# A change to a kernel

A Trainium2 kernel in raw Bass. Each change is traced through the code before it is run; then its result is given, and at the end why.

## The inputs

From the reference program:

~~~python
D_MODEL = 1024
BATCH = 1
SEQ = 256
DEPTH = 1
DEC_BATCH = 8
DEC_SEQ = 8
PAST_LEN = 2048
PAGE_SIZE = 128
MIX_WIDTH = D_MODEL
POOL_WIDTH = MIX_WIDTH // 2
POOL_WINDOWS = (2, 4, 8, 16)
POOL_GROUPS = len(POOL_WINDOWS)
POOL_GROUP_DIM = POOL_WIDTH // POOL_GROUPS
POOL_MAX = max(POOL_WINDOWS)
DN_WIDTH = MIX_WIDTH - POOL_WIDTH
DN_HEAD_DIM = 128
DN_HEADS = DN_WIDTH // DN_HEAD_DIM
CONV_W = 4
DN_CHUNK = 64
IN_WIDTH = POOL_WIDTH + 4 * DN_WIDTH + 2 * DN_HEADS
N_EXPERTS = 32
TOP_K = 4
D_FF = D_MODEL
SWIGLU_LIMIT = 7.0
SWIGLU_ALPHA = 1.702
MOE_BLOCK = 128
PLE_DIM = 256
NORM_EPS = 1e-6
kernel_name = "hybrid_pool_gdn_moe_ple_step"
~~~

The reference program's inputs, by name, type and shape:

~~~text
x_prompt: float32 [1, 256, 1024]
x_sample: float32 [8, 8, 1024]
state_pool: float32 [1, 8, 15, 512]
state_conv: float32 [1, 8, 3, 1536]
state_ssm: float32 [1, 8, 4, 128, 128]
p_prompt: float32 [1, 1, 256, 256]
p_sample: float32 [1, 8, 8, 256]
ln_mix: float32 [1, 1024]
w_in: float32 [1, 1024, 2568]
pool_w: float32 [1, 4, 128, 128]
pool_scale: float32 [1, 512]
conv_w: float32 [1, 4, 1536]
a_log: float32 [1, 4]
dt_bias: float32 [1, 4]
dn_norm: float32 [1, 128]
w_out: float32 [1, 1024, 1024]
ln_moe: float32 [1, 1024]
router_w: float32 [1, 1024, 32]
router_b: float32 [1, 32]
w_gate: float32 [1, 32, 1024, 1024]
b_gate: float32 [1, 32, 1024]
w_up: float32 [1, 32, 1024, 1024]
b_up: float32 [1, 32, 1024]
w_down: float32 [1, 32, 1024, 1024]
b_down: float32 [1, 32, 1024]
ln_ple: float32 [1, 1024]
w_ple_gate: float32 [1, 1024, 1024]
w_ple: float32 [1, 256, 1024]
final_norm: float32 [1024]
~~~

## The kernel

This version passes the check below. Parts that the changes do not touch are left out, as marked.

~~~python
from contextlib import ExitStack
import concourse.bass as bass
from concourse import mybir
F32 = mybir.dt.float32
I32 = mybir.dt.int32
BF16 = mybir.dt.bfloat16
ALU = mybir.AluOpType
ACT = mybir.ActivationFunctionType
AX_X = mybir.AxisListType.X
P = 128
D_MODEL = 1024
KT = D_MODEL // P
SEQ = 256
DB, DS = 8, 8
NSAMP = DB * DS
# ... lines 16 to 21 left out
PH = max(WINDOWS) - 1
HEADS = 4
CONV = 4
CH = CONV - 1
QKV_T = 3 * HEADS
IN_W = POOL_W + 4 * HEADS * P + 2 * HEADS
NB_IN = 5
E = 32
# ... lines 30 to 35 left out
CAP = 64
PAIRS = E // 2
TURNS = PAIRS // 2
MID = TURNS // 2
EPAD = E + 2
RING = 8
SLOT = 4096
CPM = 4
RPP = 4
CPP = 3 * CPM
NCH = PAIRS * CPP
TURN = 2 * CPP
# ... lines 48 to 51 left out
WIDE = 96
# ... lines 53 to 55 left out
IN_ORDER = [2, 1, 3, 0, 4]
# ... lines 57 to 63 left out
def aux_use(pair_half, k, first):
    return 13 * pair_half + k - (6 if first else 0)
def chain(eng, own):
    counts = {}
    def step(ins, s=None, value=None):
        s = own if s is None else s
        counts[s.name] = counts.get(s.name, 0) + 1
        ins.then_inc(s, 1)
        eng.wait_ge(s, counts[s.name] if value is None else value)
    return step
def trunk_kernel(nc, d, o):
    with ExitStack() as ctx:
        def sb(name, shape, dt=F32):
            return ctx.enter_context(nc.sbuf_tensor(name, shape, dt))
        def sem(name):
            return ctx.enter_context(nc.semaphore(name))
        ring = sb("ring", [P, RING, SLOT])
        X = sb("x_resid", [P, NT * D_MODEL])
        H = sb("h_region", [P, QKV_T * T])
        HT = sb("ht_region", [P, KT * T])
        Q = sb("q_region", [P, QKV_T * QEW])
# ... lines 85 to 96 left out
        wrout = sb("wrout", [P, KT, E])
# ... lines 98 to 111 left out
        epsb = sb("epsb", [P, 2])
# ... lines 113 to 122 left out
        hT = HT[:, :].rearrange("p (k t) -> p k t", k=KT)
# ... lines 124 to 127 left out
        wtail = Z[:, 1736:1992].rearrange("p (k c) -> p k c", k=KT)
# ... lines 129 to 151 left out
        oss = sm(150, 4)
# ... lines 153 to 156 left out
        poolw = ring[:, 5, 0:512].rearrange("p (g d) -> p g d", g=PG)
        clast = ring[:, 5, 512:512 + QKV_T * DB * CH].rearrange("p (c r) -> p c r", c=QKV_T)
        ulast = ring[:, 5, 800:800 + PG * NSAMP].rearrange("p (c r) -> p c r", c=PG)
# ... lines 160 to 170 left out
        scratch = [quads(X[:, :], P), quads(ring[:, 0, :], P), quads(hmid[:, :].bitcast(F32), NSAMP)]
# ... lines 172 to 178 left out
        oN = [scratch[0][5], scratch[1][5],
              ring[0:NSAMP, 0, 3072:3584].rearrange("p (h d) -> p h d", h=HEADS)]
        qS2 = ring[0:NSAMP, 0, 3584:4096].rearrange("p (h d) -> p h d", h=HEADS)
        s0 = ring[:, 7, :].rearrange("p (b h e) -> p b h e", b=DB, h=HEADS)
        tilepart = [(causal, ones, 0, P), (causal, ones, P, P), (segcausal, seg, SEQ, NSAMP)]
        st_conv = ring[0:DB * CH, 7, 0:QKV_T * P]
        st_pool = ring[0:DB * PH, 7, 1536:2048]
        vrows = ring[0:77, 7, 2048:2176]
        lnrows = ring[0:KT // RPP, 7, 2176:2176 + RPP * P]
        outrow = ring[:, 6, :]
        order = wrout[:, 0:2, :].rearrange("p k e -> p (k e)").bitcast(I32)[:, 0:EPAD]
        xg = HT[:, 0:1024]
        xgT = HT[:, 1024:2048].rearrange("p (k s) -> p k s", k=KT)
        ind = HT[0:3 * E, 2048:2176].bitcast(BF16).rearrange("p (b s) -> p b s", b=2)
        gbuf, ubuf, sbuf_, hidf = (Q[:, i * 1024:(i + 1) * 1024] for i in range(4))
        hidT = hidf.rearrange("p (k s) -> p k s", k=KT)
# ... lines 195 to 206 left out
        bias_w = ring[:, 6, 0:768].rearrange("p (m f) -> p m f", m=3)
        bias_p = [ring[:, 6, 768 + i * 384:1152 + i * 384].bitcast(BF16).rearrange("p (m f) -> p m f", m=3) for i in range(3)]
# ... lines 209 to 228 left out
        first = Q[:, 3512:3544]
        ordf = Q[:, 3544:3544 + EPAD]
        wple = ring[:, 0, 0:2048].rearrange("p (k f) -> p k f", k=2)
        pin = ring[:, 1, 0:768].rearrange("p (t f) -> p t f", t=NT)
        pT = ring[:, 1, 1024:1024 + 2 * T].rearrange("p (k t) -> p k t", k=2)
        wpg = ring[:, 2:4, :].rearrange("p s (k f) -> p (s k) f", k=4)
        ppb = ring[:, 4, 0:3072].rearrange("p (t f) -> p t f", t=NT)
        sg3 = Q[:, 0:3072].rearrange("p (t f) -> p t f", t=NT)
        fnb = ring[:, 1, 2048:3072]
        vecs_in = sem("vecs_in")
        lnmix_in = sem("lnmix_in")
        x_in = [sem(f"x_in{t}") for t in range(NT)]
        win_in = [sem(f"win_in{b}") for b in range(NB_IN)]
        wtail_in = sem("wtail_in")
        smalls_in = sem("smalls_in")
        hist_in = sem("hist_in")
        wout_in = sem("wout_in")
        s0_in = sem("s0_in")
        xagain_in = [sem(f"xagain_in{t}") for t in range(NT)]
        bias_in = sem("bias_in")
        bias_split = sem("bias_split")
        bias_ready = sem("bias_ready")
        wrout_in = sem("wrout_in")
        h3_zero = sem("h3_zero")
        h_gathered = sem("h_gathered")
        hi_cast = sem("hi_cast")
        mid_cast = sem("mid_cast")
        rest = sem("rest")
        low = sem("low")
        s0_scaled = sem("s0_scaled")
        chunk_in = [sem(f"chunk_in{c}") for c in range(TURN)]
        ovch_in = [sem(f"ovch_in{c}") for c in range(OV_CHUNKS)]
        wpg_in = sem("wpg_in")
# ... lines 262 to 267 stand in the diff
        ov_used = sem("ov_used")
        ov_filled = [sem(f"ov_filled{b}") for b in range(2)]
        ov_drained = [sem(f"ov_drained{b}") for b in range(2)]
        win_used = sem("win_used")
        filled = [sem(f"filled{b}") for b in range(8)]
        drained = [sem(f"drained{b}") for b in range(8)]
        consts = sem("consts")
        h_ready = sem("h_ready")
        ext_zero = sem("ext_zero")
        acc_ready = sem("acc_ready")
        ct_ready = sem("ct_ready")
        sq_ready = sem("sq_ready")
        sq_used = sem("sq_used")
        kq_rows = sem("kq_rows")
        kq_packed = sem("kq_packed")
        d_ready = sem("d_ready")
        v_step = sem("v_step")
        a_step = sem("a_step")
        g_step = sem("g_step")
        v_mark = sem("v_mark")
        a_mark = sem("a_mark")
        VM = {n: i + 1 for i, n in enumerate(
            ["bat", "ba", "sp_in", "g", "gcs", "nkq", "tok"] + [f"diff{t}" for t in range(NT)] + [f"U{t}" for t in range(NT)]
            + ["kd", "kS2", "os0", "rs0", "os2", "rs2", "os1", "rs1", "x20", "S2", "x22", "S0", "r0", "r2", "sel0", "m80", "x21a", "sse", "sel2", "m82",
               "x21b", "ssel02", "r1", "sel1", "m81", "ssel1", "sgat", "table"]
            + [f"moe{t}" for t in range(NT)] + [f"h3{t}" for t in range(NT)]
# ... lines 294 to 333 left out
        for n in (["vecA"] + [f"hT{t}{hf}" for t in range(NT) for hf in range(2)]
                  + ["pr8", "vec", "sc", "sp", "pr9", "ba", "pr10", "pr11", "bar", "pr4", "pr5", "pr6", "pr7",
                     "pr12", "nkq", "pr13", "pr14", "pr15", "gcs", "egs", "pr0", "tok", "pr1", "pr2", "pr3"]
                  + [f"{m}{t}" for t in range(NT) for m in ("G", "kk", "qk")]
# ... lines 338 to 384 left out
        chunk_src = {"g": d["w_gate"][0], "u": d["w_up"][0], "d": d["w_down"][0]}
        def load_chunk(eng, c, pair_experts, s):
            cc = c % CPP
            r = cc % CPM // 2 * RPP * P
            w = chunk_src["gud"[cc // CPM]][bass.ds(pair_experts[cc % 2], 1)]
            eng.dma_start(slot(c), w[:, r:r + RPP * P, :].rearrange("a (p k) f -> p (a k) f", p=P)).then_inc(s, 16)
        def slot(c):
            return ring[:, c % RING, :].rearrange("p (k f) -> p k f", k=RPP)
        def load_half(eng, c, pair_experts, part, s):
            cc = c % CPP
            r = cc % CPM // 2 * RPP * P
            w = chunk_src["gud"[cc // CPM]][bass.ds(pair_experts[cc % 2], 1)]
            rows = w[:, r:r + RPP * P, :].rearrange("a (p k) f -> p (a k) f", p=P)
            eng.dma_start(slot(c)[:, 2 * part:2 * part + 2], rows[:, 2 * part:2 * part + 2]).then_inc(s, 16)
        def ov_chunk(e, c):
            w = chunk_src["gud"[c // 2]][bass.ds(e, 1)]
            r = (c % 2) * 4 * P
            return w[:, r:r + 4 * P, :].rearrange("a (p k) f -> p (a k) f", p=P)
        def aux_base(b, first):
            return base[b] if first else base[b] - 3
        block = ctx.enter_context(nc.Block())
        @block.sync
        def _(sp):
            for t, (t0, n) in enumerate(TILES):
                src = d["x_prompt"][0, t0:t0 + n] if t < 2 else d["x_sample"].rearrange("b s d -> (b s) d")
                sp.dma_start(x3[0:n, t, :], src).then_inc(x_in[t], 16)
            def load_win(i):
                b = IN_ORDER[i]
# ... lines 413 to 419 stand in the diff
                sp.dma_start(vrows[r:r + k, :], d[n][0].rearrange("(k p) -> k p", p=P)).then_inc(vecs_in, 16)
                r += k
            sp.dma_start(vrows[r:r + CONV * QKV_T, :],
                         d["conv_w"][0].rearrange("j (c p) -> (j c) p", p=P)).then_inc(vecs_in, 16)
            sp.dma_start(lnrows, d["ln_moe"][0].rearrange("(c w) -> c w", w=RPP * P)).then_inc(vecs_in, 16)
            sp.dma_start(st_conv, d["state_conv"][0].rearrange("b r c -> (b r) c")).then_inc(hist_in, 16)
            sp.dma_start(st_pool, d["state_pool"][0].rearrange("b r c -> (b r) c")).then_inc(hist_in, 16)
            for m, n in enumerate(("b_gate", "b_up", "b_down")):
                sp.dma_start(bias_w[:, m, :], d[n][0].rearrange("e (q f) -> (e q) f", q=4)).then_inc(bias_in, 16)
            sp.wait_ge(small_zero, 1)
            sp.dma_start(wtail[:, :, 0:8], d["w_in"][0, :, NB_IN * 512:IN_W].rearrange("(k p) c -> p k c", p=P)
                         ).then_inc(wtail_in, 16)
            sp.dma_start(alog, d["a_log"][0:1, :].broadcast_to([P, HEADS])).then_inc(smalls_in, 16)
            sp.dma_start(dtb, d["dt_bias"][0:1, :].broadcast_to([P, HEADS])).then_inc(smalls_in, 16)
            sp.dma_start(brow[:, :], d["router_b"][0:1, :].broadcast_to([P, E])).then_inc(smalls_in, 16)
            for i in range(1, NB_IN):
                load_win(i)
            sp.wait_ge(bias_split, 1)
            for i in range(3):
                for q in range(4):
                    sp.dma_start(bias3[i * E:(i + 1) * E, :].rearrange("e (m q f) -> e m q f", m=3, q=4)[:, :, q],
                                 bias_p[i][q::4]).then_inc(bias_ready, 16)
            sp.dma_start(wrout[:, :, :], d["router_w"][0].rearrange("(k p) e -> p k e", p=P)).then_inc(wrout_in, 16)
            sp.dma_start(poolw, d["pool_w"][0].rearrange("g c e -> c g e")).then_inc(poolw_in, 16)
            is_drained(sp, "vecA"), is_drained(sp, "vec"), is_drained(sp, "sc"), is_drained(sp, "sp")
            sp.dma_start(s0, d["state_ssm"][0].rearrange("b h d e -> d b h e")).then_inc(s0_in, 16)
            for c in range(1, 5):
                sp.wait_ge(win_used, c + 1)
                load_chunk(sp, c, (0, 1), chunk_in[c])
# ... lines 449 to 456 left out
            sp.dma_start(ring[:, 5, :].rearrange("p (k f) -> p k f", k=4),
                         d["w_out"][0, 0:512].rearrange("(k p) f -> p k f", p=P)).then_inc(wout_in, 16)
            sp.wait_ge(hist_stored, 16 * 4)
            sp.dma_start(ring[:, 6, :].rearrange("p (k f) -> p k f", k=4),
# ... lines 461 to 463 left out
                t0, n = TILES[t]
                src = d["x_prompt"][0, t0:t0 + n] if t < 2 else d["x_sample"].rearrange("b s d -> (b s) d")
                sp.dma_start(x3[0:n, t, :], src).then_inc(xagain_in[t], 16)
            is_drained(sp, "oT2"), is_drained(sp, "oT1")
            load_chunk(sp, 0, (0, 1), chunk_in[0])
            sp.wait_ge(s0_stored, 16)
            load_chunk(sp, 7, (0, 1), chunk_in[7])
            is_filled(sp, "op11")
            load_chunk(sp, 5, (0, 1), chunk_in[5])
            load_chunk(sp, 6, (0, 1), chunk_in[6])
            def experts_of(pair):
                return [sp.value_load(order[0:1, bass.ds(pair * 2 + a_, 1)], min_val=0, max_val=E - 1) for a_ in range(2)]
            def pair_loads(turn, half):
                es = experts_of(turn * 2 + half)
                for c in range(CPP):
                    cc = half * CPP + c
                    sp.wait_ge(chunk_used, turn * (2 * TURN) + used(cc - RING))
                    load_chunk(sp, cc, es, chunk_in[cc])
            def turn_loads(lo, hi):
                with sp.Fori(lo, hi - 1) as i:
                    pair_loads(i, 1)
                    pair_loads(i + 1, 0)
                if hi < TURNS:
                    pair_loads(hi - 1, 1)
                    return
# ... lines 489 to 507 stand in the diff
            sp.nop().then_inc(ov_used, OV_CHUNKS)
            n_ov = sp.value_load(ov_n[0:1, 0:1], min_val=0, max_val=OV_MAX)
            def overflow_block(j):
                e = sp.value_load(ov_e[0:1, bass.ds(j, 1)], min_val=0, max_val=E - 1)
                for c in range(OV_CHUNKS):
                    sp.wait_ge(chunk_used, 2 * MID * TURN + used(c - RING))
                    sp.wait_ge(ov_used, j * OV_CHUNKS + c + 1)
                    sp.dma_start(ring[:, c, :].rearrange("p (k f) -> p k f", k=RPP), ov_chunk(e, c)
                                 ).then_inc(ovch_in[c], 16)
            with sp.If(n_ov > 0):
                with sp.Fori(0, OV_MAX) as j:
                    with sp.If(j < n_ov):
                        overflow_block(j)
            es = experts_of(2 * MID)
            for c in range(RING):
                sp.wait_ge(chunk_used, 2 * MID * TURN + used(c - RING))
                if c < OV_CHUNKS:
                    sp.wait_ge(ov_used, n_ov * OV_CHUNKS + (c + 1))
                    sp.nop().then_inc(slot_back, 1)
                load_chunk(sp, c, es, chunk_in[c])
            for c in range(RING, CPP):
                sp.wait_ge(chunk_used, 2 * MID * TURN + used(c - RING))
                load_chunk(sp, c, es, chunk_in[c])
            turn_loads(MID, TURNS)
            sp.wait_ge(chunk_used, 2 * (NCH - CPM))
# ... lines 533 to 543 left out
            for hf, name in enumerate(("yout2a", "yout2")):
                sp.wait_ge(v_mark, VM[name])
                cs = slice(hf * 512, (hf + 1) * 512)
# ... lines 547 to 551 left out
        def _(pool):
            step = chain(pool, g_step)
            g = nc.gpsimd
            step(g.memset(epsb[:, 0:1], EPS))
            step(g.memset(epsb[:, 1:2], float(P) * EPS))
# ... lines 557 to 591 left out
            for part in range(3):
                rows = slice(part * E, (part + 1) * E)
                step(g.tensor_copy(ident3[rows, :], ident[rows, part * E:part * E + EPAD]))
# ... lines 595 to 638 left out
        def _(act):
# ... lines 640 to 644 left out
            act.dma_start(vrows[0:KT, :], d["ln_mix"][0].rearrange("(k p) -> k p", p=P)).then_inc(lnmix_in, 16)
            act.wait_ge(small_zero, 1)
            step(a.activation(oss[:, 1:2], small[:, 0:1], ACT.Sqrt))
            copy(vecs[:, 0:KT], bank("vecA")[:, 0:KT], "vecA")
            for t, (t0, n) in enumerate(TILES):
# ... lines 650 to 652 left out
                step(a.activation(rstd[0:n, t:t + 1], ss[0:n, t:t + 1], ACT.Sqrt, bias=epsb[0:n, 0:1]), a_mark, AM[f"ssa{t}"])
            copy(vecs[:, KT:85], bank("vec")[:, KT:85], "vec")
# ... lines 655 to 664 left out
                step(ins, dsem("sp") if c == PG - 1 else None, uses["sp"][1] + 1)
# ... lines 666 to 672 left out
            def evacuate(c):
# ... lines 674 to 679 left out
                v, cc, hist = (ue, c, PH) if c < 4 else (qe, c - 4, CH)
                step(a.activation(prompt_cols(v, cc, hist), src[:, 0:SEQ], ACT.Copy))
                step(a.activation(sample_cols(v, cc, hist), src[:, SEQ:T].rearrange("p (b s) -> p b s", b=DB),
                                  ACT.Copy), dsem(name), uses[name][1] + 1)
            for c in (8, 9, 10, 11, 4, 5, 6, 7):
# ... lines 685 to 687 left out
                if c == 4:
# ... lines 689 to 694 left out
                    step(a.activation(tmp12[:, :, :], tmp12[:, :, :], ACT.Ln, bias=1.0), a_mark, AM["lg"])
# ... lines 696 to 721 left out
            step(a.activation(oss[:, 1:2], epsb[:, 0:1], ACT.Exp))
# ... lines 723 to 759 left out
            step(a.activation(oss[:, 1:2], epsb[:, 0:1], ACT.Sqrt))
# ... lines 761 to 782 left out
            step(a.activation(rstd[:, 0:1], ss[:, 0:1], ACT.Sqrt, bias=epsb[:, 0:1]), a_mark, AM["ss20"])
# ... lines 784 to 792 left out
            step(a.activation(rstd[0:NSAMP, 2:3], ss[0:NSAMP, 2:3], ACT.Sqrt, bias=epsb[0:NSAMP, 0:1]), a_mark, AM["ss22"])
            copy(hT[:, :, SEQ:T], bank("rT2").rearrange("p (k t) -> p k t", k=KT), "rT2")
# ... lines 795 to 801 left out
            step(a.activation(rstd[:, 1:2], ss[:, 1:2], ACT.Sqrt, bias=ssb), a_mark, AM["ss21b"])
# ... lines 803 to 809 left out
            def turn_body(i, first=False, last=False):
                for half in range(2):
                    final = last and half == 1
# ... lines 813 to 815 left out
                    def aux(k, out, width=512):
                        l = aux_use(half, k, first)
                        b, m = 6 + l % 2, l // 2
                        done = aux_base(b, first) + 1 + m + i * 13
                        act.wait_ge(filled[b], done)
                        lstep(a.activation(out, PS[:, b, 0:width], ACT.Copy), drained[b], done)
                    act.wait_ge(g_act, i * 2 + half + 2)
                    lstep(a.activation(sbuf_, gbuf, ACT.Sigmoid, scale=ALPHA), sig_act, i * 2 + half + 1)
                    if not final:
                        aux(6, xg[:, 0:512])
                        aux(7, xg[:, 512:1024])
                        aux(8, SgT[1 - half].rearrange("p t s -> p (t s)"), 384)
                    for hf in range(2):
                        cs = slice(hf * 512, (hf + 1) * 512)
                        if final:
# ... lines 831 to 833 left out
                    act.wait_ge(chunk_used, i * (2 * TURN) + 2 * (half + 1) * CPP)
                    lstep(a.activation(ybuf, PS[:, 4:6, :].rearrange("p b f -> p (b f)"), ACT.Copy),
                          y_act, i * 2 + half + 2)
# ... lines 837 to 846 left out
            turn_body(0, first=True)
# ... lines 848 to 850 left out
            def overflow_block(j):
# ... lines 852 to 861 left out
                a.activation(sbuf_, gbuf, ACT.Sigmoid, scale=ALPHA).then_inc(ovs_act, 1)
# ... lines 863 to 869 left out
                ovaux(9, xg[:, 512:1024], PS[:, 7, :])
                ovaux(18, SgT[0][:, 0:2, :], PS[:, 6, 0:256].rearrange("p (t s) -> p t s", t=2))
                ovaux(19, SgT[0][:, 2, :], PS[:, 7, 0:128], last=True)
            with act.If(n_ov > 0):
                with act.Fori(0, OV_MAX) as j:
                    with act.If(j < n_ov):
                        overflow_block(j)
            turns(MID, TURNS - 1)
            turn_body(TURNS - 1, last=True)
            copy(pT[:, 0, :], bank("pT0")[:, 0:T], "pT0")
            copy(pT[:, 1, :], bank("pT1")[:, 0:T], "pT1")
            for t, (t0, n) in enumerate(TILES):
                act.wait_ge(v_mark, VM[f"moe{t}"])
                step(a.activation(h3[0:n, t, :], x3[0:n, t, :], ACT.Square, scale=ROOT_D, accum_out=ss[0:n, t:t + 1]))
                step(a.activation(rstd[0:n, t:t + 1], ss[0:n, t:t + 1], ACT.Sqrt, bias=epsb[0:n, 0:1]),
                     a_mark, AM[f"ss3{t}"])
            for t in range(2):
                for hf in range(2):
                    copy(ppb[:, t, hf * 512:(hf + 1) * 512], bank(f"pp{t}{hf}"), f"pp{t}{hf}")
            copy(ppb[:, 2, 0:512], bank("pp20"), "pp20")
            for t in range(2):
                for hf in range(2):
                    nm = f"pg{t}{hf}"
                    is_filled(act, nm)
                    step(a.activation(sg3[:, t, hf * 512:(hf + 1) * 512], bank(nm), ACT.Sigmoid), dsem(nm), uses[nm][1] + 1)
# ... lines 895 to 900 stand in the diff
            act.wait_ge(v_mark, VM["y2a"])
            step(a.activation(h3[0:NSAMP, 2, 0:512], x3[0:NSAMP, 2, 0:512], ACT.Square, scale=ROOT_D,
                              accum_out=ss[0:NSAMP, 2:3]), a_mark, AM["ss42a"])
            act.wait_ge(v_mark, VM["y2b"])
            step(a.activation(h3[0:NSAMP, 2, 512:1024], x3[0:NSAMP, 2, 512:1024], ACT.Square, scale=ROOT_D,
                              accum_out=ssb[0:NSAMP]))
            act.wait_ge(v_mark, VM["sse2"])
            step(a.activation(rstd[0:NSAMP, 2:3], ss[0:NSAMP, 2:3], ACT.Sqrt, bias=ssb[0:NSAMP]), a_mark, AM["ss42"])
        @block.tensor
        def _(pe):
            mm = nc.tensor.matmul
            seen = [0] * 8
            def fill(name):
                b, k = uses[name]
                assert k == seen[b], (name, k, seen[b])
                seen[b] += 1
                can_fill(pe, name)
                return PS[:, b, :]
            def tr(out, in_):
                n = in_.shape[0]
                return nc.tensor.transpose(out, in_, ident[0:n, 0:n])
            pe.wait_ge(consts, 1)
            pe.wait_ge(lnmix_in, 16)
            tr(fill("vecA")[:, 0:KT], vrows[0:KT, :]).then_inc(fsem("vecA"), 1)
            def turn_vectors():
# ... lines 926 to 928 left out
                for k in range(RPP):
                    ins = tr(ps[:, 77 + k:85:RPP], lnrows[:, k::RPP])
# ... lines 931 to 939 left out
                last.then_inc(fsem("sp"), 1)
            def transposes(prefix, ready=None, order=range(NT)):
                for t in order:
# ... lines 943 to 947 left out
                    for hf in range(2):
                        ps = fill(f"{prefix}{t}{hf}")
                        for k in range(4):
                            c0 = (hf * 4 + k) * P
                            last = tr(ps[:, k * n:(k + 1) * n], h3[0:n, t, c0:c0 + P])
# ... lines 953 to 956 left out
                    is_drained(pe, f"hT{t}{hf}")
            def gate_inputs():
                pe.wait_ge(wtail_in, 16)
                ps = fill("ba")
                mm(ps[:, 0:T], zerob[:, 0:P], zerob[:, 0:T], start=True, stop=False, skip_group_check=True)
                for k in range(KT):
                    c0 = 32 * (k % 4)
                    last = mm(ps[c0:c0 + 32, 0:T], wtail[:, k, :], hT[:, k, :], start=False, stop=(k >= 4),
                              tile_position=(0, c0), skip_group_check=True)
                last.then_inc(fsem("ba"), 1)
            def token_scalars(name, src, pick):
                ps = fill(name)
                for t, (t0, n) in enumerate(TILES):
                    last = mm(ps[0:n, t * 8:(t + 1) * 8], src[:, t0:t0 + n], pick, start=True, stop=True)
                last.then_inc(fsem(name), 1)
            def sums(ps, half):
                for h in range(HEADS):
                    last = mm(ps[32 * h:32 * h + 32, 0:T], onesab[:, half, :], sqb[h], start=False, stop=(half == 1),
                              tile_position=(0, 32 * h), skip_group_check=True)
                return last
            def project(c):
                i = IN_ORDER.index(c // 4)
                if c % 4 == 0:
                    pe.wait_ge(win_in[i], 16)
                w = ring[:, i, :].rearrange("p (k c) -> p k c", k=KT)
# ... lines 982 to 987 stand in the diff
                if c % 4 == 3:
                    is_filled(pe, name)
                    pe.nop().then_inc(win_used, 1)
            project(8)
            turn_vectors()
            project(9)
            gate_inputs()
            project(10)
            project(11)
            pe.wait_ge(consts, 3)
            pe.wait_ge(v_mark, VM["bat"])
            token_scalars("bar", bat, sel8[:, :])
            for c in (4, 5, 6, 7, 12):
                project(c)
            nps = fill("nkq")
            mm(nps[:, 0:T], zerob[:, 0:P], zerob[:, 0:T], start=True, stop=False, skip_group_check=True)
            pe.wait_ge(sq_ready, 4)
            sums(nps, 0).then_inc(sq_used, 1)
            for c in (13, 14, 15):
                project(c)
            pe.wait_ge(sq_ready, 8)
            sums(nps, 1).then_inc(fsem("nkq"), 1)
            pe.wait_ge(v_mark, VM["g"])
            ps = fill("gcs")
            for t, (L, one, t0, n) in enumerate(tilepart):
# ... lines 1013 to 1031 left out
            for t, (L, one, t0, n) in enumerate(tilepart):
                per_head(f"G{t}", n, n, lambda h: gl[0:n, t, h:h + 1].broadcast_to([n, n]), lambda h: L[0:n, 0:n])
                per_head(f"kk{t}", n, n, lambda h: ct[:, 4 + h, t0:t0 + n], lambda h: ct[:, 4 + h, t0:t0 + n])
# ... lines 1035 to 1071 left out
            for t, (t0, n) in enumerate(TILES):
# ... lines 1073 to 1077 left out
                if t < 2:
                    pre, c0 = (("kN", 4), ("vN", 8))[t]
                    for u, (u0, m) in enumerate(TILES):
                        ps = fill(f"{pre}{u}")
                        for h in range(HEADS):
                            last = tr(ps[0:m, h * P:(h + 1) * P], ct[:, c0 + h, u0:u0 + m])
# ... lines 1084 to 1087 left out
            for s in range(1, LEVELS):
                ts = [t for t in range(NT) if t < 2 or s < 3]
                for t in ts:
# ... lines 1091 to 1096 left out
                    if s == LEVELS - 1:
# ... lines 1098 to 1102 left out
                        continue
                    per_head(f"P{s}{t}", n, n, lambda h: sc[2][:, h, :], lambda h: sc[4][:, h, :])
                for t in ts:
# ... lines 1106 to 1110 left out
                    if s == LEVELS - 1:
# ... lines 1112 to 1116 left out
                        continue
# ... lines 1118 to 1125 left out
            def state_update(h):
                pe.wait_ge(vmasked, h + 1)
                for q in range(2):
                    nm = f"ns{h}{'ab'[q]}"
                    rows = slice(q * NSAMP // 2, (q + 1) * NSAMP // 2)
                    mm(fill(nm), kN[rows, 2, h, :], vmb[rows, h % 2].rearrange("p b d -> p (b d)"), start=True, stop=True
                       ).then_inc(fsem(nm), 1)
            wo = ring[:, 5:7, :].rearrange("p s (k f) -> p (s k) f", k=4)
            def full_product(prefix, t, w):
                t0, n = TILES[t]
                if n == P:
                    for hf in range(2):
                        ps = fill(f"{prefix}{t}{hf}")
                        for k in range(KT):
                            last = mm(ps, hT[:, k, t0:t0 + n], w[:, k, hf * 512:(hf + 1) * 512],
                                      start=(k == 0), stop=(k == KT - 1))
# ... lines 1142 to 1144 left out
                for k in range(KT):
                    for hf in range(2):
                        last = mm(halves[hf], hT[:, k, t0:t0 + n], w[:, k, hf * 512:(hf + 1) * 512],
                                  start=(k == 0), stop=(k == KT - 1))
                        if k == KT - 1:
                            last.then_inc(fsem(f"{prefix}{t}{hf}"), 1)
            def projection_part(t, hf, ks, ps):
                t0, n = TILES[t]
                for k in ks:
                    last = mm(ps, hT[:, k, t0:t0 + n], wo[:, k, hf * 512:(hf + 1) * 512],
                              start=(k == 0), stop=(k == KT - 1))
                if KT - 1 in ks:
                    last.then_inc(fsem(f"op{t}{hf}"), 1)
            def turn_raw(name, t, ks):
                t0, n = TILES[t]
                ps = fill(name)
                for i, k in enumerate(ks):
                    last = tr(ps[:, i * n:(i + 1) * n], x3[0:n, t, k * P:(k + 1) * P])
                last.then_inc(fsem(name), 1)
            def logits(t):
                t0, n = TILES[t]
                ps = fill(f"lg{t}")
                for k in range(KT):
                    last = mm(ps[0:n, 0:E], hT[:, k, t0:t0 + n], wrout[:, k, :], start=(k == 0), stop=(k == KT - 1))
# ... lines 1169 to 1233 left out
            def gather(k0, fills):
                for hf in range(2):
                    ps, sm_ = fills(k0 + hf)
                    for t in range(NT):
                        for i, part in enumerate(h_parts):
                            last = mm(ps, Sselb[:, t, :], part(t)[:, hf * 512:(hf + 1) * 512],
                                      start=(t == 0 and i == 0), stop=(t == NT - 1 and i == 2))
                    last.then_inc(sm_, 1)
            def turn(k0, fills, src):
                for hf in range(2):
                    ps, sm_ = fills(k0 + hf)
                    for k in range(4):
                        c0 = hf * RPP * P
                        last = tr(ps[:, k * P:(k + 1) * P], src[:, c0 + k:c0 + RPP * P:RPP])
# ... lines 1248 to 1261 left out
            for c0, last_one in ((0, strictb), (E, onesb)):
                mm(ps[:, c0:c0 + E], onesb[:, :], selb[:, 0, :], start=True, stop=False)
                mm(ps[:, c0:c0 + E], onesb[:, :], selb[:, 2, :], start=False, stop=False)
                last = mm(ps[:, c0:c0 + E], last_one[:, :], selb[:, 1, :], start=False, stop=True)
# ... lines 1266 to 1270 left out
            for hf, nm in enumerate(("ga", "gb")):
                is_drained(pe, nm)
                ps = fill(("xta", "xtb")[hf])
                c0 = hf * RPP * P
                for k in range(4):
                    last = tr(ps[:, k * P:(k + 1) * P], xg[:, c0 + k:c0 + RPP * P:RPP])
# ... lines 1277 to 1289 left out
            def turn_body(i, n_ov=None, first=False, last=False):
                if True:
                    for half in range(2):
                        pair = i * 2 + half
                        final = last and half == 1
                        width = P // 4 if final else CAP
                        def aux(k):
                            l = aux_use(half, k, first)
                            b, m = 6 + l % 2, l // 2
                            pe.wait_ge(drained[b], aux_base(b, first) + m + i * 13)
                            return PS[:, b, :], filled[b]
                        def scatter_before(ks):
                            for k in ks:
                                t, hf = k // 2, k % 2
                                n = TILES[t][1]
                                ps, sm_ = aux(k)
                                mm(ps[0:n, :], SgT[1 - half][:, t, 0:n], ybuf[:, hf * 512:(hf + 1) * 512],
                                   start=True, stop=True).then_inc(sm_, 1)
                        def turn_hidden(hf):
                            ps = fill(f"hd{hf}")
                            for k in range(4):
                                c1 = hf * RPP * P
                                ins = tr(ps[:, k * P:(k + 1) * P], ubuf[:, c1 + k:c1 + RPP * P:RPP])
                            ins.then_inc(fsem(f"hd{hf}"), 1)
                        def rows_turned():
                            for b in (6, 7):
                                pe.wait_ge(drained[b], aux_base(b, first) + i * 13 + half * ((4 if b == 6 else 3) if first
                                                                                           else (7 if b == 6 else 6)))
                        def product(c0, b0, lhs, bias, operand=None):
                            for hf in range(2):
                                mm(PS[:, b0 + hf, :], ind[:, half, :],
                                   biases[bias][:, hf * 512:(hf + 1) * 512], start=True, stop=False, skip_group_check=True)
                            if operand:
                                operand()
# ... lines 1324 to 1329 stand in the diff
                                for kk in range(RPP):
                                    k = (c - c0) // 2 * RPP + kk
                                    if kk == 2 and bias == 2 and half == 0:
                                        pe.wait_ge(first_half[(c - c0) // 2], 32)
# ... lines 1334 to 1339 stand in the diff
                                    for hf in range(2):
                                        for s0_ in range(0, P, width):
                                            a_ = s0_ // (WIDE if width < CAP else CAP)
                                            ins = mm(PS[s0_:s0_ + width, b0 + hf, :], lhs[:, k, s0_:s0_ + width],
                                                     w[a_][:, kk, hf * 512:(hf + 1) * 512],
# ... lines 1345 to 1350 stand in the diff
                        if n_ov is not None and half == 0:
                            for s in ov_drained:
                                pe.wait_ge(s, n_ov * OV_USES + 1)
                        pe.wait_ge(g_act, pair + 1)
                        product(0, 0, xgT, 0, rows_turned)
                        pe.wait_ge(y_act, pair + 1)
                        if not (first and half == 0):
                            scatter_before(range(0, 4) if final else range(0, 6))
                        pe.wait_ge(up_act, pair + 1)
                        product(CPM, 2, xgT, 1)
                        if final:
                            scatter_before(range(4, 6))
                            pe.wait_ge(g_act, pair + 2)
                            pe.wait_ge(hid_act, pair + 1)
                            turn_hidden(0)
                        else:
                            pe.wait_ge(pair_sel, pair + 2)
                            pe.wait_ge(low, NT)
                            gather(6, aux)
                            ps, sm_ = aux(8)
                            for t in range(NT):
                                ins = tr(ps[:, t * P:(t + 1) * P], Sgat[:, t, :])
                            ins.then_inc(sm_, 1)
                            pe.wait_ge(hid_act, pair + 1)
                            turn(9, aux, ubuf)
                            turn(11, aux, xg)
                        product(2 * CPM, 4, hidT, 2)
# ... lines 1378 to 1386 left out
            turn_body(0, first=True)
# ... lines 1388 to 1395 left out
            def overflow_block(j):
# ... lines 1397 to 1400 left out
                def ovproduct(c0, b0, lhs, bias):
                    for hf in range(2):
                        mm(PS[:, b0 + hf, :], ind[:, 0, :],
                           biases[bias][:, hf * 512:(hf + 1) * 512], start=True, stop=False)
                    for c in range(c0, c0 + 2):
                        pe.wait_ge(ovch_in[c], j * 16 + 16)
                        w = ring[:, c, :].rearrange("p (k f) -> p k f", k=4)
                        for kk in range(4):
                            k = (c - c0) * 4 + kk
                            for hf in range(2):
                                last = mm(PS[:, b0 + hf, :], lhs[:, k, :], w[:, kk, hf * 512:(hf + 1) * 512],
                                          start=False, stop=(k == KT - 1))
# ... lines 1413 to 1458 left out
            for t in range(2):
                t0, n = TILES[t]
                for hf in range(2):
                    cs = slice(hf * 512, (hf + 1) * 512)
# ... lines 1463 to 1481 left out
            sample_product("pg20", hT, wpg, KT)
        @block.vector
        def _(dve):
# ... lines 1485 to 1545 left out
            mark(v.memset(oss[:, 0:1], 0.0), "bat")
# ... lines 1547 to 1576 left out
            mark(v.memset(oss[:, 0:1], 0.0), "nkq")
# ... lines 1578 to 1583 left out
            mark(v.memset(oss[:, 0:1], 0.0), "tok")
# ... lines 1585 to 1588 left out
            step(v.tensor_tensor(wrout[:, :, :], wrout[:, :, :],
                                 vec("ln_moe", 0, KT).unsqueeze(2).broadcast_to([P, KT, E]), ALU.mult))
# ... lines 1591 to 1618 left out
            for t, (L, one, t0, n) in enumerate(tilepart):
# ... lines 1620 to 1622 left out
                is_filled(dve, f"kk{t}")
                drain(v.tensor_tensor(N, ps4(f"kk{t}", n, n), D, ALU.mult), f"kk{t}")
# ... lines 1625 to 1633 left out
            for t, (t0, n) in enumerate(TILES):
                is_filled(dve, f"T{t}")
                drain(v.tensor_copy(scratch[t][4], ps4(f"T{t}", n, n)), f"T{t}")
                if t == 0:
# ... lines 1638 to 1640 left out
                    mark(v.memset(oss[:, 0:1], 0.0), "kd")
# ... lines 1642 to 1653 left out
            for s in range(1, LEVELS):
                ts = [t for t in range(NT) if t < 2 or s < 3]
                for t in ts:
                    n = TILES[t][1]
                    is_filled(dve, f"P{s}{t}")
                    if s == LEVELS - 1:
                        drain(v.tensor_copy(scratch[t][5][64:P, :, 0:64], ps4(f"P{s}{t}", P, P)[64:P, :, 0:64]), f"P{s}{t}")
                        continue
# ... lines 1662 to 1664 left out
                for t in ts:
                    n = TILES[t][1]
                    for nm, m in ((f"Q{s}{t}", 4), (f"QT{s}{t}", 3)):
                        if nm in uses:
                            is_filled(dve, nm)
                            if s == LEVELS - 1:
                                corner = scratch[t][m][0:64, :, 64:P]
                                drain(v.tensor_tensor(corner, corner, ps4(nm, P, P)[0:64, :, 64:P], ALU.subtract), nm)
                                continue
# ... lines 1674 to 1763 left out
            drain(v.tensor_copy(oss[:, 0:1], bank("S2")[:, 0:1]), "S2")
# ... lines 1765 to 1770 left out
            mark(v.memset(oss[:, 0:1], 0.0), "S0")
# ... lines 1772 to 1798 left out
            def select(half, es, wide=CAP):
                cols = ((0, wide), (wide, P))
                def match(a_):
                    (c0, c1), e = cols[a_], es[a_]
                    io = iotaf[:, 1:c1 - c0 + 1].unsqueeze(1).broadcast_to([P, NT, c1 - c0])
                    rv = rank[:, bass.ds(e, 1), :].rearrange("p a t -> p (a t)").unsqueeze(2).broadcast_to([P, NT, c1 - c0])
                    return v.tensor_tensor(Sselb[:, :, c0:c1], io, rv, ALU.is_equal)
                def weigh(a_):
                    (c0, c1), e = cols[a_], es[a_]
                    ev = gate[:, bass.ds(e, 1), :].rearrange("p a t -> p (a t)").unsqueeze(2).broadcast_to([P, NT, c1 - c0])
                    return v.tensor_tensor(Sgat[:, :, c0:c1], Sselb[:, :, c0:c1], ev, ALU.mult)
                def mark_expert(a_):
                    (c0, c1), e = cols[a_], es[a_]
                    return v.tensor_copy(ind[:, half, c0:c1], ident3[:, bass.ds(e, 1)].broadcast_to([3 * E, c1 - c0]))
                return match, weigh, mark_expert
            def experts_of(pair):
                return [dve.value_load(order[0:1, bass.ds(pair * 2 + a_, 1)], min_val=0, max_val=E) for a_ in range(2)]
# ... lines 1816 to 1827 left out
            for a_ in range(2):
                cols = slice(a_ * CAP, (a_ + 1) * CAP)
                ins = v.tensor_tensor(Sgat[:, :, cols], Ssel[:, :, cols],
                                      gate[:, a_, :].unsqueeze(2).broadcast_to([P, NT, CAP]), ALU.mult)
                mark(ins, "sgat") if a_ else step(ins)
# ... lines 1833 to 1856 left out
            step(v.tensor_tensor(first, onehot[:, 0, :], onehot[:, 1, :], ALU.subtract))
            step(v.tensor_scalar(first, first, float(WIDE - CAP), float(CAP), ALU.mult, ALU.add))
            for bi in range(2):
                step(v.tensor_scalar(ovec[:, :, bi], first, float(bi * P), None, ALU.add))
# ... lines 1861 to 1880 left out
            def turn_body(i, first=False, last=False):
                if True:
                    VPP = 7
                    for half in range(2):
                        pair = i * 2 + half
                        final = last and half == 1
                        cnt_ = [0]
                        def lstep(ins):
                            cnt_[0] += 1
                            k = half * VPP + cnt_[0]
# ... lines 1891 to 1895 left out
                        def aux(k, op, *args):
                            l = aux_use(half, k, first)
                            b, m = 6 + l % 2, l // 2
                            done = aux_base(b, first) + 1 + m + i * 13
                            dve.wait_ge(filled[b], done)
                            lmark(op(*args), drained[b], done)
                        def auxbank(k):
                            return PS[:, 6 + aux_use(half, k, first) % 2, :]
                        def add_rows(ks):
                            for k in ks:
# ... lines 1906 to 1911 left out
                        if not final:
                            match, weigh, mark_expert = select(1 - half, experts_of(pair + 1),
                                                               WIDE if last and half == 0 else CAP)
                            lstep(match(0)), lstep(match(1)), lstep(weigh(0)), lstep(weigh(1))
                        if not (first and half == 0):
                            add_rows(range(0, 4) if final else range(0, 6))
                        dve.wait_ge(chunk_used, i * (2 * TURN) + 2 * (half * CPP + CPM))
                        lmark(v.tensor_scalar(gbuf, PS[:, 0:2, :].rearrange("p b f -> p (b f)"), LIMIT, None, ALU.min),
                              g_act, pair + 2)
                        if not final:
                            lstep(mark_expert(0))
                            lmark(mark_expert(1), pair_sel, pair + 2)
                        dve.wait_ge(chunk_used, i * (2 * TURN) + 2 * (half * CPP + 2 * CPM))
                        if final:
                            dve.wait_ge(sig_act, pair + 1)
                            for hf in range(2):
                                cs = slice(hf * 512, (hf + 1) * 512)
# ... lines 1929 to 1945 left out
            turn_body(0, first=True)
# ... lines 1947 to 2018 left out
            for t in range(2):
                for hf in range(2):
                    cs = slice(hf * 512, (hf + 1) * 512)
# ... lines 2022 to 2042 left out
            for hf, name in enumerate(("yout2a", "yout2")):
                cs = slice(hf * 512, (hf + 1) * 512)
                mark(v.scalar_tensor_tensor(out=h3[0:NSAMP, 2, cs], in0=x3[0:NSAMP, 2, cs], scalar=rstd[0:NSAMP, 2:3],
                                            in1=fnb[0:NSAMP, cs], op0=ALU.mult, op1=ALU.mult), name)
_INS = ['x_prompt', 'x_sample', 'state_pool', 'state_conv', 'state_ssm', 'p_prompt', 'p_sample', 'ln_mix', 'w_in',
        'pool_w', 'pool_scale', 'conv_w', 'a_log', 'dt_bias', 'dn_norm', 'w_out', 'ln_moe', 'router_w', 'router_b',
        'w_gate', 'b_gate', 'w_up', 'b_up', 'w_down', 'b_down', 'ln_ple', 'w_ple_gate', 'w_ple', 'final_norm']
# ... lines 2050 to 2067 left out
~~~

## The check

Each version is built for the chip and then run in the instruction-level simulator with its race detector on. The run must end, and the outputs must be finite and agree with the reference within bounds. A version can fail by a data race, a semaphore race, a deadlock, NaN or inf, wrong values, a read of memory that it has not written, or a refusal by the build. The simulator fills memory that was never written with NaN and refuses most reads of bytes that still belong to an earlier tile.

## Change 1, to the kernel above

~~~diff
--- before.py
+++ after.py
@@ -262,6 +262,10 @@
         tail_in = sem("tail_in")
         fnb_in = sem("fnb_in")
         out_done = sem("out_done")
+        win_half = sem("win_half")
+        quarter_used = sem("quarter_used")
+        quarter_in = sem("quarter_in")
+        up_half = [sem(f"up_half{c}") for c in range(2)]
         first_half = [sem(f"first_half{c}") for c in range(CPM // 2)]
         last_half = [sem(f"last_half{c}") for c in range(CPM)]
         chunk_used = sem("chunk_used")
@@ -413,7 +417,11 @@
                 sp.dma_start(ring[:, i, :].rearrange("p (k c) -> p k c", k=KT),
                              d["w_in"][0, :, b * 512:(b + 1) * 512].rearrange("(k p) c -> p k c", p=P)
                              ).then_inc(win_in[i], 16)
-            load_win(0)
+            w0 = ring[:, 0, :].rearrange("p (k c) -> p k c", k=KT)
+            c0 = IN_ORDER[0] * 512
+            for ks, s in ((slice(0, KT // 2), win_in[0]), (slice(KT // 2, KT), win_half)):
+                sp.dma_start(w0[:, ks], d["w_in"][0, :, c0:c0 + 512].rearrange("(k p) c -> p k c", p=P)[:, ks]
+                             ).then_inc(s, 16)
             r = KT
             for n in ("ln_moe", "ln_ple", "pool_scale", "dn_norm"):
                 k = d[n].shape[1] // P
@@ -489,19 +497,35 @@
                 es = experts_of(2 * hi - 1)
                 for c in range(CPP, TURN):
                     sp.wait_ge(chunk_used, (hi - 1) * (2 * TURN) + used(c - RING))
-                    if c < TURN - CPM:
+                    if c < TURN - CPM - 2:
                         load_chunk(sp, c, es, chunk_in[c])
+                    elif c % 2 and c < TURN - CPM:
+                        load_half(sp, c - 1, es, 0, chunk_in[c - 1])
+                        load_half(sp, c, es, 0, chunk_in[c])
+                        load_half(sp, c - 1, es, 1, up_half[0])
+                        load_half(sp, c, es, 1, up_half[1])
                     elif c % 2:
                         load_half(sp, c - 1, es, 0, chunk_in[c - 1])
                         load_half(sp, c, es, 0, chunk_in[c])
                         load_half(sp, c - 1, es, 1, last_half[c - 1 - TURN])
                         load_half(sp, c, es, 1, last_half[c - TURN])
+            def load_row(c, kk, s):
+                cc = c % CPP
+                r = cc % CPM // 2 * RPP * P
+                rows = d["w_down"][0][cc % 2:cc % 2 + 1, r:r + RPP * P, :].rearrange("a (p k) f -> p (a k) f", p=P)
+                sp.dma_start(slot(c)[:, kk:kk + 1], rows[:, kk:kk + 1]).then_inc(s, 16)
+            for cc in (RING, RING + 1):
+                sp.wait_ge(quarter_used, cc - RING + 1)
+                load_row(cc, 0, quarter_in)
             for c in range(RING, CPP):
                 if c % 2:
                     continue
                 for part, after in ((0, half_used), (1, used)):
                     for cc in (c, c + 1):
                         sp.wait_ge(chunk_used, after(cc - RING))
+                        if part == 0 and c == RING:
+                            load_row(cc, 1, chunk_in[cc])
+                            continue
                         load_half(sp, cc, (0, 1), part, chunk_in[cc] if part == 0 else first_half[(cc - RING) // 2])
             sp.wait_ge(v_mark, VM["table"])
             turn_loads(0, MID)
@@ -895,6 +919,7 @@
                 act.wait_ge(v_mark, VM[f"y{t}"])
                 step(a.activation(h3[:, t, :], x3[:, t, :], ACT.Square, scale=ROOT_D, accum_out=ss[:, t:t + 1]))
                 step(a.activation(rstd[:, t:t + 1], ss[:, t:t + 1], ACT.Sqrt, bias=epsb[:, 0:1]), a_mark, AM[f"ss4{t}"])
+            step(a.activation(oss[:, 1:2], epsb[:, 0:1], ACT.Sigmoid))
             is_filled(act, "pg20")
             step(a.activation(sg3[:, 2, 0:512], bank("pg20"), ACT.Sigmoid), a_mark, AM["sg2"])
             step(a.activation(oss[:, 1:2], epsb[:, 0:1], ACT.Sqrt))
@@ -982,6 +1007,8 @@
                 name = f"pr{c}"
                 ps = fill(name)
                 for k in range(KT):
+                    if c == 4 * IN_ORDER[0] and k == KT // 2:
+                        pe.wait_ge(win_half, 16)
                     last = mm(ps[:, 0:T], w[:, k, (c % 4) * P:(c % 4 + 1) * P], hT[:, k, :],
                               start=(k == 0), stop=(k == KT - 1))
                 last.then_inc(fsem(name), 1)
@@ -1324,6 +1351,8 @@
                             for c in range(c0, c0 + CPM, 2):
                                 if final and bias == 2:
                                     is_drained(pe, f"hd{(c - c0) // 2}")
+                                if first and half == 0 and bias == 2 and c == c0:
+                                    pe.wait_ge(quarter_in, 32)
                                 for a_ in range(2):
                                     pe.wait_ge(chunk_in[half * CPP + c + a_], i * 16 + 16)
                                 w = [slot(half * CPP + c + a_) for a_ in range(2)]
@@ -1334,6 +1363,9 @@
                                     if kk == 2 and bias == 2 and final and c == c0:
                                         pe.wait_ge(hid_act, pair + 2)
                                         turn_hidden(1)
+                                    if kk == 2 and bias == 1 and final and c > c0:
+                                        for a_ in range(2):
+                                            pe.wait_ge(up_half[a_], 16)
                                     if kk == 2 and bias == 2 and half and last:
                                         for a_ in range(2):
                                             pe.wait_ge(last_half[c - c0 + a_], 16)
@@ -1345,6 +1377,8 @@
                                                      start=False, stop=(k == KT - 1),
                                                      skip_group_check=True,
                                                      **({"tile_position": (0, s0_)} if width < CAP else {}))
+                                            if first and half == 0 and bias == 0 and c == 0 and kk == 0 and hf == 1:
+                                                ins.then_inc(quarter_used, 1)
                                             if kk % 2 and hf == 1 and s0_ + width in (CAP if width == CAP else WIDE, P):
                                                 ins.then_inc(chunk_used, 1)
                         pe.wait_ge(pair_sel, pair + 1)
~~~

### Trace

1. The hunks in order.
 - H1 adds the semaphores `win_half`, `quarter_used`, `quarter_in` and `up_half[0..1]`.
 - H2 replaces `load_win(0)` by two DMAs into ring slot 0, k 0..3 on `win_in[0]` and k 4..7 on `win_half`.
 - H3 changes the last branch of `turn_loads`, so chunks 18 and 19 load as halves, the second halves on `up_half`. It adds `load_row`, loads row 0 of chunks 8 and 9 early behind `quarter_used`, and makes their former part 0 load row 1 only.
 - H4 adds an ACT Sigmoid into `oss[:, 1:2]`.
 - H5 adds `pe.wait_ge(win_half, 16)` in `project`.
 - H6 adds `pe.wait_ge(quarter_in, 32)` before the first down product.
 - H7 adds waits on `up_half` at kk 2 of the final up product.
 - H8 adds `quarter_used` increments on PE matmuls.

2. H1. Are there enough semaphores? The Trainium skill's overview gives 256 per core, of which some are reserved. Five are added. The largest printed lists are `chunk_in` with TURN = 24, then 8 + 8 for `filled` and `drained`, and a few of 2 to 6. Around 70 single names are visible. The left-out lines could hold more, but nothing printed passes the limit.

3. H2 and H5. `w0 = ring[:, 0, :].rearrange("p (k c) -> p k c", k=KT)` is [128, 8, 512]. `w0[:, 0:4]` and `w0[:, 4:8]` cover it exactly. The source is column 2*512 = 1024 onward, rearranged to [128, 8, 512] with the same k slices, so the shapes agree at [128, 4, 512]. `load_win` uses `b = IN_ORDER[i]`, which is 2 for i = 0, so the columns match the old ones.

4. Does a reader meet k 4..7 before it has landed? `project(8)` has 8 // 4 = 2 and `IN_ORDER.index(2)` = 0. It waits `win_in[0]` at 16, which covers the first half only. At k == 4 the test `c == 4 * IN_ORDER[0]` is 8 == 8, so `pe.wait_ge(win_half, 16)` stands before the k = 4 matmul. Projects 9, 10 and 11 come after it in the PE stream and inherit the order. Project 4 has i = 1 and its own full load. Each of the two semaphores gets one DMA of 16, so no partial count can satisfy a wait. Slot 0 is rewritten only later, by users ordered behind products that consume all eight k. The new Python name `c0` in the sync function is a plain value; the printed lines there never read another `c0`.

5. Can the wait inside an open accumulation group hurt? The matmul at k = 0 has start, and later ones add to the same bank. A PE wait issues no write to PSUM. `fill` has claimed bank "pr8" until `fsem(name)` fires at the end, so nobody reads it meanwhile.

6. H3, tail loads. The branch runs with hi = 8 and c from 12 to 23; TURN - CPM = 20 and TURN - CPM - 2 = 18.
 - c = 12..17: `load_chunk` as before.
 - c = 18: waits for `used(10)`. It is not below 18, `c % 2` is 0, and both elifs fail. Nothing is loaded yet.
 - c = 19: waits for `used(11)`, then loads 18 part 0 on `chunk_in[18]`, 19 part 0 on `chunk_in[19]`, 18 part 1 on `up_half[0]` and 19 part 1 on `up_half[1]`.
 - c = 20..23: unchanged, on `last_half[0..3]`, because `c - 1 - TURN` is -5 + ..., for c = 21 index -4, which is list entry 0.
 Both halves of 18 and 19 together write rows 0:2 and 2:4 of slots 2 and 3. Both slots' previous readers are covered by the waits of c = 18 and 19, already passed.

7. H7. Which product reads 18 and 19? `product(CPM, 2, xgT, 1)` has c0 = 4 and c in 4, 6; with half = 1, chunk index 12 + 6 = 18. The PE waits `chunk_in[18]` and `[19]` at i*16 + 16 = 128 for i = 7. Each turn adds 16 to each, and the last turn's 16 now comes from part 0. The sum remains 8*16. At kk = 2 with `bias == 1 and final and c > c0`, c = 6 > 4 holds and both `up_half` are awaited at 16 before rows 2 and 3 are read. `final` is true only for i = 7, half 1, the very turn for which the halves are loaded. In turn 7's half 0 the chunks are 6 and 7, loaded whole by `pair_loads`. No reader is left without its wait, and each `up_half` is raised by one DMA only.

8. Can the delay of c = 18's load block anything? The next wait, for `used(11)`, needs the PE to finish chunk 11. That needs chunks up to 11 of the half before, all issued, and not chunk 18. No cycle.

9. H8. For first, half 0, bias 0, c = 0, kk = 0 and width = CAP = 64, the order is hf 0 with s0_ 0, 64, then hf 1 with s0_ 0, 64. The increments sit on hf 1: the one with a_ = 0 gives 1 and the one with a_ = 1 gives 2. At 1, both reads of row 0 in slot 0 have been issued before it; the Trainium skill's TensorE page says matmuls complete in program order. At 2, row 0 of slot 1 is free too. The `chunk_used` increments need `kk % 2`, so no matmul carries both.

10. H3, early rows. For cc = 8 the wait is `quarter_used >= 1`, slot 8 % 8 = 0; for cc = 9 it is 2, slot 1. Thus each wait names its own slot. `load_row(8, 0, ...)`: cc % CPP = 8, 8 % 4 // 2 = 0, r = 0, expert 0. For 9 the expert is 1. This equals `(0, 1)[cc % 2]` in the static pair, and "gud"[8 // 4] is "d", `w_down`. Source `rows[:, 0:1]` is [128, 1, 1024] with the (p k) interleave of `load_half`, and destination `slot(c)[:, 0:1]` is [128, 1, 1024]. Widths agree.

11. Is every row of chunks 8 and 9 loaded once? Row 0 by the early loop; row 1 by `load_row(cc, 1, chunk_in[cc])` behind `half_used`; rows 2:4 by `load_half` part 1 on `first_half[0]`. For c = 10 the condition `c == RING` fails and halves load as before. `chunk_in[8]` and `[9]` still gain 16 each in the first turn, so later turns' i*16 + 16 remain right.

12. H6. In `product(2 * CPM, 4, hidT, 2)` of the first half, c = c0 = 8: the PE waits `quarter_in` at 32, the full sum of two DMAs. The Trainium skill's DMA page warns about a shared semaphore when an intermediate value is used; here only the total is awaited. Then `chunk_in[8]`, `[9]` at 16 cover row 1, and `first_half[0]` at 32 covers rows 2 and 3 at kk = 2.

13. Could the sync queue deadlock on `quarter_used`? The PE raises it in the first kk of product 0, needing chunks 0 and 1, issued above that point. The next old wait, for chunk 0's first half, is met later by the same product. The PE's `quarter_in` wait comes after all of product 0, so no cycle forms.

14. H4. `step(a.activation(oss[:, 1:2], epsb[:, 0:1], ACT.Sigmoid))` reads the memset constant and writes a scratch cell that the ACT code also writes in its Sqrt and Exp preloads. `step` waits for its own completion before the later Sqrt write to the cell, so the two are ordered. `chain` counts dynamically, so no value shifts; marks on `a_mark` are separate. The DVE lines write `oss[:, 0:1]`, a different cell. Sigmoid of 1e-6 is finite.

15. Weighing. No count, shape or order was found broken. The riskiest new access is the early DMA over row 0 of slots 0 and 1 while the PE still reads rows 1 to 3; `ins.then_inc(quarter_used, 1)` on the last row-0 matmul of each slot closes it, with `pe.wait_ge(quarter_in, 32)` on the reading side. The forecast is a pass; the remaining doubt lies in left-out definitions such as `half_used`.

Verdict before the run: it passes the check (chance of passing: 90 in 100).

### Result

The version passed the check. It also gave the right result on a Trainium2 chip.

## Why change 1 passed

A near version failed with a semaphore race:

~~~text
SemaphoreRace: PE (I-2031) waits for semaphore $105 win_in0 >= 16, which can be met by SP (I-55) (incremented it to 16) and also by SP (I-56) (incremented it to 32): on hardware the wait may pass after either.
~~~

From that version to this one:

~~~diff
--- before.py
+++ after.py
@@ -263,4 +263,5 @@
         fnb_in = sem("fnb_in")
         out_done = sem("out_done")
+        win_half = sem("win_half")
         quarter_used = sem("quarter_used")
         quarter_in = sem("quarter_in")
@@ -419,7 +420,7 @@
             w0 = ring[:, 0, :].rearrange("p (k c) -> p k c", k=KT)
             c0 = IN_ORDER[0] * 512
-            for ks in (slice(0, KT // 2), slice(KT // 2, KT)):
+            for ks, s in ((slice(0, KT // 2), win_in[0]), (slice(KT // 2, KT), win_half)):
                 sp.dma_start(w0[:, ks], d["w_in"][0, :, c0:c0 + 512].rearrange("(k p) c -> p k c", p=P)[:, ks]
-                             ).then_inc(win_in[0], 16)
+                             ).then_inc(s, 16)
             r = KT
             for n in ("ln_moe", "ln_ple", "pool_scale", "dn_norm"):
@@ -1008,5 +1009,5 @@
                 for k in range(KT):
                     if c == 4 * IN_ORDER[0] and k == KT // 2:
-                        pe.wait_ge(win_in[0], 32)
+                        pe.wait_ge(win_half, 16)
                     last = mm(ps[:, 0:T], w[:, k, (c % 4) * P:(c % 4 + 1) * P], hT[:, k, :],
                               start=(k == 0), stop=(k == KT - 1))
~~~

The easiest place to break is the split load of ring slot 0. The two DMAs are issued back to back with no wait between them, and `project(8)` starts on k 0..3 while k 4..7 may still be in flight. The line that keeps it right is `for ks, s in ((slice(0, KT // 2), win_in[0]), (slice(KT // 2, KT), win_half))`, paired with `pe.wait_ge(win_half, 16)` before k == 4. Each semaphore gets one increment of 16, so 16 on `win_in[0]` means that the first half has landed.

The near version put both DMAs on `win_in[0]`. Its message says that the PE wait `win_in0 >= 16` can be met by I-55 (to 16) and also by I-56 (to 32). That wait is the unchanged `pe.wait_ge(win_in[i], 16)`. The near version's later wait for 32 asked for the full sum and is not the one named.

The rule comes from the message and from the Trainium skill's DMA page: a DMA's 16 is made of increments from engines that finish independently, so two DMAs in flight on one semaphore can reach 16 together before the first has landed. `quarter_in` is also shared by two DMAs, but its only printed wait is for the total, 32.

The trace in hindsight. The forecast was right. Step 4 decided it: "Each of the two semaphores gets one DMA of 16, so no partial count can satisfy a wait", which is exactly the property that the near version lacked. Step 12 applied the same rule to `quarter_in`.

Step 2 is false in "Around 70 single names are visible": the printed kernel and diff context declare 40 single semaphores before the change and the change adds three; about a dozen more are only used in printed lines. The conclusion does not depend on it.

Steps 6, 8 and 11 lean on `used` and `half_used`, whose definitions are left out. The pass settles for the checker the doubt about `half_used` named in step 15, and the build settles the semaphore total. Step 15 ranked the row-0 reuse as riskiest; the near run failed at the slot 0 split.

To carry over. When one load is split into two DMAs so that the consumer can start on the first part, check that a wait for the first part alone uses a semaphore which the second DMA does not raise, or that the second DMA's increment is ordered after that wait or after the first DMA's increment. Otherwise a shared semaphore serves only a wait for the sum of both.
